# Rescheduling the input-norm square sums and pairing the attention score blocks in a hybrid mixer layer

A Trainium2 kernel in Tile, reviewed for correctness before it was run.

## The reference

~~~python
import math
import jax, jax.numpy as jnp
from jax import lax
import numpy as np
D_MODEL = 1024
BATCH = 1
SEQ = 512
DEPTH = 1
D_SC = 512
SC_KERNEL = 3
D_POOL = 512
POOL_WINDOWS = (2, 4, 8, 16)
N_POOL_GROUPS = 4
POOL_GROUP = D_POOL // N_POOL_GROUPS
POOL_OUT_GROUP = D_MODEL // N_POOL_GROUPS
D_CONF = 512
CONF_KERNEL = 31
N_DIFF_HEADS = 4
DIFF_HEAD_DIM = 64
D_DIFF_QK = N_DIFF_HEADS * 2 * DIFF_HEAD_DIM
D_DIFF_V = N_DIFF_HEADS * 2 * DIFF_HEAD_DIM
Q_BLOCK = 128
N_BRANCHES = 4
N_IN = 3 * D_SC + D_POOL + 2 * D_CONF + 2 * D_DIFF_QK + D_DIFF_V + N_BRANCHES * D_MODEL
D_FF = 2816
FFN_KERNEL = 3
EPS = 1e-6
kernel_name = "hybrid_parallel_gated_mixers"
def rms_norm(x, g):
    xf = x.astype(jnp.float32)
    y = xf * lax.rsqrt(jnp.mean(xf * xf, axis=-1, keepdims=True) + EPS)
    return (y * g.astype(jnp.float32)).astype(x.dtype)
def layer_norm(x, g, b):
    xf = x.astype(jnp.float32)
    mu = jnp.mean(xf, axis=-1, keepdims=True)
    var = jnp.mean(jnp.square(xf - mu), axis=-1, keepdims=True)
    y = (xf - mu) * lax.rsqrt(var + EPS)
    return (y * g.astype(jnp.float32) + b.astype(jnp.float32)).astype(x.dtype)
def causal_dwconv(x, w):
    ksz, ch = w.shape
    rhs = w.astype(x.dtype)[:, None, :]
    return lax.conv_general_dilated(
        x, rhs, window_strides=(1,), padding=[(ksz - 1, 0)],
        dimension_numbers=("NWC", "WIO", "NWC"), feature_group_count=ch)
def pool_mixer(xp, w_pool, scale):
    b, s, _ = xp.shape
    xg = xp.astype(jnp.float32).reshape(b, s, N_POOL_GROUPS, POOL_GROUP)
    cs = jnp.cumsum(xg, axis=1)
    t = jnp.arange(s)
    outs = []
    for g, w in enumerate(POOL_WINDOWS):
        csg = cs[:, :, g]
        lag = jnp.pad(csg, ((0, 0), (w, 0), (0, 0)))[:, :s]
        count = jnp.minimum(t + 1, w).astype(jnp.float32)[None, :, None]
        outs.append((csg - lag) / count - xg[:, :, g])
    pooled = jnp.stack(outs, axis=2).astype(xp.dtype)
    y = jnp.einsum("bsgc,gco->bsgo", pooled, w_pool.astype(xp.dtype))
    return y.reshape(b, s, D_MODEL) * scale.astype(xp.dtype)
def conformer_conv(u, conv_w, conv_b, ln_g, ln_b, w_out):
    a, gate = jnp.split(u, 2, axis=-1)
    y = a * jax.nn.sigmoid(gate)
    y = causal_dwconv(y, conv_w) + conv_b.astype(y.dtype)
    y = layer_norm(y, ln_g, ln_b)
    y = jax.nn.silu(y)
    return y @ w_out.astype(y.dtype)
def diff_attention(q, k, v, q_norm, k_norm, lq1, lk1, lq2, lk2, subln, lam_init):
    b, s, _ = q.shape
    hd = DIFF_HEAD_DIM
    q = rms_norm(q.reshape(b, s, N_DIFF_HEADS, 2, hd), q_norm) * (hd ** -0.5)
    k = rms_norm(k.reshape(b, s, N_DIFF_HEADS, 2, hd), k_norm)
    v = v.reshape(b, s, N_DIFF_HEADS, 2 * hd)
    qt = jnp.transpose(q, (0, 2, 3, 1, 4))
    kt = jnp.transpose(k, (0, 2, 3, 1, 4))
    vt = jnp.transpose(v, (0, 2, 1, 3))
    lam = (jnp.exp(jnp.sum(lq1.astype(jnp.float32) * lk1.astype(jnp.float32)))
           - jnp.exp(jnp.sum(lq2.astype(jnp.float32) * lk2.astype(jnp.float32)))
           + lam_init)
    nb = s // Q_BLOCK
    q_blocks = jnp.moveaxis(qt.reshape(b, N_DIFF_HEADS, 2, nb, Q_BLOCK, hd), 3, 0)
    starts = jnp.arange(nb, dtype=jnp.int32) * Q_BLOCK
    kpos = jnp.arange(s, dtype=jnp.int32)
    def attend(args):
        qb, start = args
        sc = jnp.einsum("bhmqd,bhmkd->bhmqk", qb, kt).astype(jnp.float32)
        qpos = start + jnp.arange(Q_BLOCK, dtype=jnp.int32)
        mask = kpos[None, :] <= qpos[:, None]
        p = jax.nn.softmax(jnp.where(mask, sc, -jnp.inf), axis=-1)
        a = (p[:, :, 0] - lam * p[:, :, 1]).astype(vt.dtype)
        return jnp.einsum("bhqk,bhkv->bhqv", a, vt)
    o = lax.map(attend, (q_blocks, starts))
    o = jnp.transpose(o, (1, 0, 3, 2, 4)).reshape(b, s, N_DIFF_HEADS, 2 * hd)
    o = rms_norm(o, subln) * (1.0 - lam_init)
    return o.reshape(b, s, D_DIFF_V)
def conv_glu_ffn(h, w_up, conv_w, w_down):
    u = causal_dwconv(h @ w_up.astype(h.dtype), conv_w)
    gate, up = jnp.split(u, 2, axis=-1)
    return (jax.nn.silu(gate) * up) @ w_down.astype(h.dtype)
def setup_inputs(seed: int = 0) -> dict:
    key = jax.random.key(seed)
    ks = jax.random.split(key, 32)
    L = DEPTH
    f32 = jnp.float32
    def nrm(k, shape, scale):
        return jax.random.normal(k, shape, f32) * scale
    def gain(k, shape):
        return 1.0 + 0.02 * jax.random.normal(k, shape, f32)
    return {
        "x": nrm(ks[0], (BATCH, SEQ, D_MODEL), 1.0),
        "mix_norm": gain(ks[1], (L, D_MODEL)),
        "w_in": nrm(ks[2], (L, D_MODEL, N_IN), D_MODEL ** -0.5),
        "sc_conv": nrm(ks[3], (L, SC_KERNEL, D_SC), SC_KERNEL ** -0.5),
        "sc_out": nrm(ks[4], (L, D_SC, D_MODEL), D_SC ** -0.5),
        "pool_w": nrm(ks[5], (L, N_POOL_GROUPS, POOL_GROUP, POOL_OUT_GROUP), POOL_GROUP ** -0.5),
        "pool_scale": 1.0 + 0.1 * jax.random.normal(ks[6], (L, D_MODEL), f32),
        "conf_conv": nrm(ks[7], (L, CONF_KERNEL, D_CONF), CONF_KERNEL ** -0.5),
        "conf_conv_b": nrm(ks[8], (L, D_CONF), 0.02),
        "conf_ln_g": gain(ks[9], (L, D_CONF)),
        "conf_ln_b": nrm(ks[10], (L, D_CONF), 0.02),
        "conf_out": nrm(ks[11], (L, D_CONF, D_MODEL), D_CONF ** -0.5),
        "q_norm": gain(ks[12], (L, DIFF_HEAD_DIM)),
        "k_norm": gain(ks[13], (L, DIFF_HEAD_DIM)),
        "lambda_q1": nrm(ks[14], (L, DIFF_HEAD_DIM), 0.1),
        "lambda_k1": nrm(ks[15], (L, DIFF_HEAD_DIM), 0.1),
        "lambda_q2": nrm(ks[16], (L, DIFF_HEAD_DIM), 0.1),
        "lambda_k2": nrm(ks[17], (L, DIFF_HEAD_DIM), 0.1),
        "diff_subln": gain(ks[18], (L, 2 * DIFF_HEAD_DIM)),
        "diff_out": nrm(ks[19], (L, D_DIFF_V, D_MODEL), D_DIFF_V ** -0.5),
        "w_o": nrm(ks[20], (L, D_MODEL, D_MODEL), D_MODEL ** -0.5),
        "ffn_norm": gain(ks[21], (L, D_MODEL)),
        "ffn_up": nrm(ks[22], (L, D_MODEL, 2 * D_FF), D_MODEL ** -0.5),
        "ffn_conv": nrm(ks[23], (L, FFN_KERNEL, 2 * D_FF), FFN_KERNEL ** -0.5),
        "ffn_down": nrm(ks[24], (L, D_FF, D_MODEL), D_FF ** -0.5),
    }
def reference(x, mix_norm, w_in, sc_conv, sc_out, pool_w, pool_scale, conf_conv, conf_conv_b,
              conf_ln_g, conf_ln_b, conf_out, q_norm, k_norm, lambda_q1, lambda_k1, lambda_q2,
              lambda_k2, diff_subln, diff_out, w_o, ffn_norm, ffn_up, ffn_conv, ffn_down):
    b, s, _ = x.shape
    widths = [D_SC, D_SC, D_SC, D_POOL, 2 * D_CONF, D_DIFF_QK, D_DIFF_QK, D_DIFF_V,
              N_BRANCHES * D_MODEL]
    offsets = [int(o) for o in np.cumsum(widths)[:-1]]
    for l in range(DEPTH):
        lam_init = 0.8 - 0.6 * math.exp(-0.3 * l)
        h = rms_norm(x, mix_norm[l])
        z = h @ w_in[l].astype(h.dtype)
        sc_b, sc_c, sc_x, pool_in, conf_in, q, k, v, gate_logits = jnp.split(z, offsets, axis=-1)
        y_sc = (sc_b * causal_dwconv(sc_c * sc_x, sc_conv[l])) @ sc_out[l].astype(h.dtype)
        y_pool = pool_mixer(pool_in, pool_w[l], pool_scale[l])
        y_conf = conformer_conv(conf_in, conf_conv[l], conf_conv_b[l], conf_ln_g[l],
                                conf_ln_b[l], conf_out[l])
        y_diff = diff_attention(q, k, v, q_norm[l], k_norm[l], lambda_q1[l], lambda_k1[l],
                                lambda_q2[l], lambda_k2[l], diff_subln[l], lam_init)
        y_diff = y_diff @ diff_out[l].astype(h.dtype)
        gates = jax.nn.sigmoid(gate_logits.astype(jnp.float32)).reshape(b, s, N_BRANCHES, D_MODEL)
        ys = jnp.stack([y_sc, y_pool, y_conf, y_diff], axis=2)
        merged = jnp.sum(gates.astype(ys.dtype) * ys, axis=2)
        x = x + merged @ w_o[l].astype(h.dtype)
        h2 = rms_norm(x, ffn_norm[l])
        x = x + conv_glu_ffn(h2, ffn_up[l], ffn_conv[l], ffn_down[l])
    return x
_first_inputs = setup_inputs
def setup_inputs(seed=0):
    import zlib
    import numpy as np
    out = dict(_first_inputs(seed))
    spreads = {}
    factors = {'conf_conv_b': 5.331,
     'conf_ln_g': 8.0,
     'conf_ln_b': 8.0,
     'q_norm': 8.0,
     'k_norm': 7.813,
     'lambda_q1': 8.0,
     'diff_subln': 8.0,
     'ffn_norm': 4.487}
    for name, (base, spread) in spreads.items():
        noise = np.random.default_rng([zlib.crc32(name.encode()), seed]).standard_normal(out[name].shape)
        drawn = base * np.exp(spread * noise) if base else spread * noise
        out[name] = __import__('jax').numpy.asarray(drawn.astype(out[name].dtype))
    for name, factor in factors.items():
        out[name] = (out[name] * factor).astype(out[name].dtype)
    return out
_narrow_inputs = setup_inputs
def setup_inputs(seed=0):
    out = dict(_narrow_inputs(seed))
    wider = {'pool_scale': 4.48, 'conf_ln_g': 3.67, 'conf_ln_b': 3.41, 'diff_subln': 3.37}
    for name, times in wider.items():
        mean = out[name].mean()
        out[name] = (mean + times * (out[name] - mean)).astype(out[name].dtype)
    return out
_drawn_inputs = setup_inputs
def setup_inputs(seed=0):
    import zlib
    import numpy as np
    out = dict(_drawn_inputs(seed))
    spreads = {}
    factors = {}
    for name, (base, spread) in spreads.items():
        noise = np.random.default_rng([zlib.crc32(name.encode()), seed]).standard_normal(out[name].shape)
        drawn = base * np.exp(spread * noise) if base else spread * noise
        out[name] = __import__('jax').numpy.asarray(drawn.astype(out[name].dtype))
    for name, factor in factors.items():
        out[name] = (out[name] * factor).astype(out[name].dtype)
    return out
~~~

## The kernel before

This version passed the check below.

~~~python
import math
from contextlib import ExitStack
import concourse.bass as bass
import concourse.tile as tile
from concourse import mybir
from concourse._compat import with_exitstack
from concourse.masks import make_identity
F32 = mybir.dt.float32
F32R = mybir.dt.float32r
AF = mybir.ActivationFunctionType
ALU = mybir.AluOpType
AX = mybir.AxisListType
P = 128
T = 512
D = 1024
KD = D // P
HEADS = 4
HD = 64
DFF = 2816
NP = DFF // P
WINDOWS = (2, 4, 8, 16)
CK = 31
EPS = 1e-6
LAM_INIT = 0.8 - 0.6 * math.exp(0.0)
CW = 1024
TW = T + 16
GW = T + CK - 1
MID = 35
LEAD = 96
TAIL = 120
UPC = CW // P
AHEAD = 2
STEP = 13
TAP0 = 32
TAP1 = 560
VLAG = 8
OLAG = 8
WARM = 8
START = 2
PIECES = 4
PLAG = 8
NLAG = 11
ALAG = 6
HP = 0
RLAG = 6
QLAG = 24
MANUAL = []
LAG = 20
NEG = -1.0e30
COLS = {}
_n = 0
for _name, _w in (
    ("mix_norm", 8), ("ffn_norm", 8), ("sc_conv", 12), ("conf_conv", 4 * CK), ("conf_b", 4),
    ("ln_g", 4), ("ln_b", 4), ("pool_scale", 8), ("q_norm", 1), ("k_norm", 1), ("subln", 1),
    ("lam", 4 * HD), ("ffn_conv", 3 * 2 * NP),
):
    COLS[_name] = _n
    _n += _w
NCOLS = _n
NG = 16
@with_exitstack
def hybrid_layer_kernel(ctx: ExitStack, tc: tile.TileContext, xT: bass.AP, w: bass.AP, cols: bass.AP, out: bass.AP):
    nc = tc.nc
    const = ctx.enter_context(tc.tile_pool(name="const", bufs=1))
    big = ctx.enter_context(tc.tile_pool(name="big", bufs=1))
    wp = ctx.enter_context(tc.tile_pool(name="wp", bufs=3))
    mid = ctx.enter_context(tc.tile_pool(name="mid", bufs=MID))
    tmp = ctx.enter_context(tc.tile_pool(name="tmp", bufs=10))
    wide = ctx.enter_context(tc.tile_pool(name="wide", bufs=4))
    sm = ctx.enter_context(tc.tile_pool(name="sm", bufs=4))
    psum = ctx.enter_context(tc.tile_pool(name="psum", bufs=8, space=bass.MemoryType.PSUM))
    def bank(name):
        return psum.tile([P, T], F32, tag="bank", name=name)
    def t2(name, dt=F32):
        return tmp.tile([P, TW], dt, tag="tmp", name=name)[:, :T]
    def m2(name, dt=F32R):
        return mid.tile([P, T], dt, tag="mid", name=name)
    def padded(name, n, pool=tmp, tag="tmp", width=TW):
        t = pool.tile([P, width], F32, tag=tag, name=name)
        nc.gpsimd.memset(t[:, :n], 0.0)
        return t
    chunks = []
    n_chunks = w.shape[0]
    early = []
    def fetch(c, pieces=1):
        raw = wp.tile([P, CW], F32, tag="raw", name=f"wr{c}", bufs=2)
        for i in range(pieces):
            s = slice(i * CW // pieces, (i + 1) * CW // pieces)
            nc.sync.dma_start(raw[:, s], w[c][:, s])
        return raw
    def load_chunk(pieces=1):
        c = len(chunks)
        raw = early.pop(0) if early else fetch(c)
        hi = wp.tile([P, CW], F32R, tag="whi", name=f"wh{c}", bufs=3)
        lo = wp.tile([P, CW], F32R, tag="wlo", name=f"wl{c}", bufs=3)
        with tc.high_priority(HP):
            for i in range(pieces):
                s = slice(i * CW // pieces, (i + 1) * CW // pieces)
                nc.scalar.copy(hi[:, s], raw[:, s])
                nc.vector.tensor_tensor(out=lo[:, s], in0=raw[:, s], in1=hi[:, s].bitcast(F32), op=ALU.subtract)
        chunks.append((hi, lo))
    events = []
    state = {"unit": 0}
    def at(u, f):
        events.append((u, len(events), f))
        events.sort(key=lambda e: e[:2])
    def after(d, f):
        at(state["unit"] + d, f)
    def unit(width=1):
        u = state["unit"]
        state["unit"] += width
        while events and events[0][0] <= u:
            events.pop(0)[2]()
        c, o = divmod(u, UPC)
        while len(chunks) <= min(c + AHEAD, n_chunks - 1):
            load_chunk()
        s = slice(o * P, (o + width) * P)
        return chunks[c][0][:, s], chunks[c][1][:, s]
    def mm3(ps, a, b, start, stop):
        nc.tensor.matmul(ps, a[0], b[0], start=start, stop=False)
        nc.tensor.matmul(ps, a[0], b[1], start=False, stop=False)
        nc.tensor.matmul(ps, a[1], b[0], start=False, stop=stop)
    def project(ps, act):
        n = len(act)
        for k in range(n):
            mm3(ps, unit(), act[k], k == 0, k == n - 1)
    def project_pair(names, act):
        n = len(act)
        pss = [bank(x) for x in names]
        ws = [[] for _ in names]
        for i, ps in enumerate(pss):
            for k in range(n):
                ws[i].append(unit())
                if k < n - 1:
                    mm3(ps, ws[i][k], act[k], k == 0, False)
        for i, ps in enumerate(pss):
            mm3(ps, ws[i][n - 1], act[n - 1], n == 1, True)
        return pss
    def split(src, name, scale=None, dst=None):
        hi, lo = dst or (m2(name + "h"), m2(name + "l"))
        if scale is None:
            nc.scalar.copy(hi, src)
            nc.vector.tensor_tensor(out=lo, in0=src, in1=hi.bitcast(F32), op=ALU.subtract)
        else:
            nc.scalar.activation(hi, src, AF.Copy, scale=scale)
            nc.vector.scalar_tensor_tensor(
                out=lo, in0=src, scalar=scale, in1=hi.bitcast(F32), op0=ALU.mult, op1=ALU.subtract)
        return hi, lo
    def tsplit(src, name):
        return split(src, name, dst=(t2(name + "h", F32R), t2(name + "l", F32R)))
    gains = const.tile([P, LEAD], F32, name="gains")[:, :NG]
    ones32 = const.tile([P, P], F32, name="ones32")
    ones = const.tile([P, P], F32R, name="ones")
    ident = const.tile([P, P], F32, name="ident")
    total = const.tile([P, T], F32, name="total")
    mask = const.tile([P, T], F32, name="mask")
    rs = const.tile([P, T], F32, name="rs")
    colt = const.tile([P, NCOLS - NG], F32, name="colt")
    def col(name, i=0, n=1):
        o = COLS[name] + i
        return gains[:, o:o + n] if o < NG else colt[:, o - NG:o - NG + n]
    nc.gpsimd.memset(ones32, 1.0)
    nc.scalar.copy(ones, ones32)
    xin = [big.tile([P, 4, T], F32, tag=f"od{i}", name=f"xin{i}") for i in range(2)]
    hs = big.tile([P, KD, 2, T], F32R, name="hs")
    at_ = [big.tile([P, 4, T], F32R, name=f"at{i}") for i in range(2)]
    xt = [xin[k // 4][:, k % 4, :] for k in range(KD)]
    raw = []
    def raw_in(k):
        raw.append(split(xt[k], f"raw{k}", scale=col("mix_norm", k)))
    nc.sync.dma_start(xt[0], xT[0])
    nc.sync.dma_start(gains, cols[:, :NG])
    early.append(fetch(0, 2))
    nc.sync.dma_start(xt[1], xT[1])
    early.append(fetch(1))
    nc.sync.dma_start(xin[0][:, 2:4, :], xT[2:4].rearrange("k p t -> p k t"))
    nc.sync.dma_start(xin[1], xT[4:8].rearrange("k p t -> p k t"))
    zeros = t2("zeros", F32R)
    nc.vector.memset(zeros.bitcast(F32), 0.0)
    warm = psum.tile([P, T], F32, tag="bank", name="warm")
    for i in range(WARM):
        nc.tensor.matmul(warm, zeros[:, :P], zeros, start=True, stop=True)
    def add_square(total, src, first, name, eng=None):
        q = total if first else t2(name)
        nc.scalar.activation(q, src, AF.Square)
        if not first:
            (eng or nc.vector).tensor_tensor(out=total, in0=total, in1=q, op=ALU.add)
    with tc.manual_schedule(engines={mybir.EngineType.Activation, mybir.EngineType.DVE}):
        raw_in(0)
        load_chunk(PIECES)
        raw_in(1)
        load_chunk(2)
        for k in range(2):
            add_square(total, xt[k], k == 0, f"sq{k}", nc.gpsimd)
    nc.sync.dma_start(colt, cols[:, NG:])
    if MANUAL:
        ctx.enter_context(tc.manual_schedule(engines={getattr(mybir.EngineType, e) for e in MANUAL}))
    epsc = const.tile([P, 1], F32, name="epsc")
    nc.gpsimd.memset(epsc, EPS)
    make_identity(nc, ident)
    nc.gpsimd.memset(mask, 0.0)
    nc.gpsimd.affine_select(
        out=mask[:, T - P:], in_=mask[:, T - P:], pattern=[[-1, P]], base=0, channel_multiplier=1,
        compare_op=ALU.is_ge, fill=NEG)
    inv = const.tile([P, 16], F32, name="inv")
    for i in range(15):
        nc.gpsimd.memset(inv[:, i:i + 1], 1.0 / (i + 1))
    half = const.tile([P, 32 + TAIL], F32, name="half")[:, :32]
    nc.gpsimd.memset(half, -0.5)
    def rsqrt(ps, scale, dst, name):
        v = t2(name + "v")
        nc.scalar.activation(v, ps, AF.Identity, scale=scale, bias=epsc)
        s = t2(name + "s")
        nc.scalar.activation(s, v, AF.Ln)
        nc.scalar.activation(dst, s, AF.Exp, scale=-0.5)
        nc.vector.tensor_tensor(out=s, in0=dst, in1=dst, op=ALU.mult)
        nc.vector.scalar_tensor_tensor(out=s, in0=s, scalar=-0.5, in1=v, op0=ALU.mult, op1=ALU.mult)
        nc.vector.scalar_tensor_tensor(out=dst, in0=s, scalar=1.5, in1=dst, op0=ALU.add, op1=ALU.mult)
        return dst
    def rsqrt_small(sums, scale, n, name):
        v = sm.tile([P, 32], F32, tag="rv", name=f"{name}v")
        nc.vector.tensor_scalar(out=v[:, :n], in0=sums, scalar1=scale, scalar2=EPS, op0=ALU.mult, op1=ALU.add)
        r = sm.tile([P, 32], F32, tag="rr", name=f"{name}r")
        nc.gpsimd.tensor_tensor(out=r[:, :n], in0=v[:, :n], in1=half[:, :n], op=ALU.pow)
        return r
    def colsum(total, name):
        a = tsplit(total, name)
        ps = bank(name)
        nc.tensor.matmul(ps, ones, a[0], start=True, stop=False)
        nc.tensor.matmul(ps, ones, a[1], start=False, stop=True)
        return ps
    rsT = const.tile([P, 4], F32, name="rsT")
    rs2T = const.tile([P, 4], F32, name="rs2T")
    glus = [padded(f"glu{j}", CK - 1, wide, "wide", GW) for j in range(4)]
    def conf_glu(j, pa, pg):
        g = t2(f"g{j}")
        nc.vector.tensor_tensor(out=g, in0=pg, in1=rs, op=ALU.mult)
        nc.scalar.activation(g, g, AF.Sigmoid)
        nc.vector.tensor_tensor(out=g, in0=g, in1=rs, op=ALU.mult)
        nc.vector.tensor_tensor(out=glus[j][:, CK - 1:], in0=pa, in1=g, op=ALU.mult)
    first = [bank(f"ca{i}") for i in range(4)]
    def input_norm():
        ps = bank("ss1")
        for t in range(4):
            nc.tensor.matmul(ps[:, t:t + 1], total[:, t * P:(t + 1) * P], ones32[:, :1], start=True, stop=True)
        r = rsqrt_small(ps[:, :4], 1.0 / D, 4, "r1")
        nc.vector.tensor_copy(rsT, r[:, :4])
        nc.vector.scalar_tensor_tensor(
            out=rs2T, in0=rsT, scalar=1.0 / HD, in1=rsT, op0=ALU.mult, op1=ALU.mult)
        after(RLAG, spread_norm)
    def spread_norm():
        pb = bank("rsb")
        for t in range(4):
            nc.tensor.matmul(
                pb[:, t * P:(t + 1) * P], rsT[:, t:t + 1].broadcast_to([P, P]), ident, start=True, stop=True)
        nc.scalar.copy(rs, pb)
        conf_glu(0, *first[:2])
        conf_glu(1, *first[2:])
    for k in range(KD):
        if k >= 2:
            raw_in(k)
            add_square(total, xt[k], k == 0, f"sq{k}", nc.gpsimd)
        for ps in first:
            mm3(ps, unit(), raw[k], k == 0, k == KD - 1)
    input_norm()
    h = []
    def norm(k):
        t = t2(f"hn{k}")
        nc.vector.scalar_tensor_tensor(
            out=t, in0=xt[k], scalar=col("mix_norm", k), in1=rs, op0=ALU.mult, op1=ALU.mult)
        h.append(split(t, f"h{k}", dst=(hs[:, k, 0, :], hs[:, k, 1, :])))
    for j in range(2, 4):
        pa, pg = bank(f"pa{j}"), bank(f"pg{j}")
        project(pa, raw)
        project(pg, raw)
        conf_glu(j, pa, pg)
    for k in range(KD):
        after(NLAG * k, lambda k=k: norm(k))
    acc31 = [None] * 4
    def tap(j, i):
        wc = col("conf_conv", j * CK + i)
        if i == 0:
            acc31[j] = m2(f"cacc{j}", F32)
            nc.vector.tensor_scalar(
                out=acc31[j], in0=glus[j][:, :T], scalar1=wc, scalar2=col("conf_b", j), op0=ALU.mult, op1=ALU.add)
        else:
            nc.vector.scalar_tensor_tensor(
                out=acc31[j], in0=glus[j][:, i:i + T], scalar=wc, in1=acc31[j], op0=ALU.mult, op1=ALU.add)
    def time_major(name):
        pss = [bank(f"{name}{t}") for t in range(4)]
        for k in range(KD):
            wk = unit(4)
            for t in range(4):
                a = (raw[k][0][:, t * P:(t + 1) * P], raw[k][1][:, t * P:(t + 1) * P])
                mm3(pss[t], a, wk, k == 0, k == KD - 1)
        return pss
    def grouped(a):
        return a.rearrange("p (g d) -> p g d", d=HD)
    def qk_norm(name, pss):
        rows = []
        for t in range(4):
            q = t2(f"{name}q{t}")
            nc.scalar.activation(q, pss[t], AF.Square)
            sums = sm.tile([P, 8], F32, tag="sums", name=f"{name}ss{t}")
            nc.vector.tensor_reduce(out=sums, in_=grouped(q), op=ALU.add, axis=AX.X)
            nc.vector.tensor_scalar(
                out=sums, in0=sums, scalar1=rs2T[:, t:t + 1], scalar2=EPS, op0=ALU.mult, op1=ALU.add)
            nc.gpsimd.tensor_tensor(out=sums, in0=sums, in1=half[:, :8], op=ALU.pow)
            rows.append(sums)
        def apply(t):
            n = m2(f"{name}n{t}", F32)
            nc.vector.scalar_tensor_tensor(
                out=grouped(n), in0=grouped(pss[t]), scalar=rsT[:, t:t + 1],
                in1=rows[t].unsqueeze(2).broadcast_to([P, 8, HD]), op0=ALU.mult, op1=ALU.mult)
            rows[t] = n
        for t in range(4):
            after(ALAG + 2 * t, lambda t=t: apply(t))
        return rows
    def qk_heads(name, rows, gain):
        heads = []
        for i in range(HEADS):
            pt = bank(f"{name}T{i}")
            for t in range(4):
                nc.tensor.transpose(pt[:, t * P:(t + 1) * P], rows[t][:, i * P:(i + 1) * P], ident)
            heads.append(split(pt, f"{name}h{i}", scale=gain))
        return heads
    qg = const.tile([P, 1], F32, name="qg")
    nc.vector.tensor_scalar(out=qg, in0=col("q_norm"), scalar1=HD ** -0.5, scalar2=None, op0=ALU.mult)
    og = const.tile([P, 1], F32, name="og")
    nc.vector.tensor_scalar(out=og, in0=col("subln"), scalar1=1.0 - LAM_INIT, scalar2=None, op0=ALU.mult)
    lamt = t2("lamt")[:, :2 * HD].rearrange("p (a d) -> p a d", d=HD)
    lv = col("lam", 0, 4 * HD).rearrange("p (a d) -> p a d", d=HD)
    for i in range(2):
        nc.vector.tensor_tensor(out=lamt[:, i, :], in0=lv[:, 2 * i, :], in1=lv[:, 2 * i + 1, :], op=ALU.mult)
    lam2 = sm.tile([P, 2], F32, tag="lam2", name="lam2")
    nc.vector.tensor_reduce(out=lam2, in_=lamt, op=ALU.add, axis=AX.X)
    lam = const.tile([P, 1], F32, name="lamc")
    taps = [(j, i) for j in range(4) for i in range(CK)]
    u1, u2 = state["unit"] + TAP0, state["unit"] + TAP1
    for n, (j, i) in enumerate(taps):
        at(u1 + (u2 - u1) * n // len(taps), lambda j=j, i=i: tap(j, i))
    qrows = qk_norm("q", time_major("q"))
    qT, kT = [], []
    after(QLAG, lambda: qT.extend(qk_heads("q", qrows, qg)))
    krows = qk_norm("k", time_major("k"))
    after(QLAG, lambda: kT.extend(qk_heads("k", krows, col("k_norm"))))
    vps = time_major("v")
    od = [big.tile([P, HEADS, T], F32R, tag=f"od{i}", name=f"od{i}") for i in range(2)]
    v = [split(vps[t], f"v{t}", scale=rsT[:, t:t + 1]) for t in range(4)]
    nc.scalar.activation(lam2, lam2, AF.Exp)
    nc.vector.tensor_tensor(out=lam, in0=lam2[:, 0:1], in1=lam2[:, 1:2], op=ALU.subtract)
    nc.vector.tensor_scalar(out=lam, in0=lam, scalar1=LAM_INIT, scalar2=None, op0=ALU.add)
    def scores(i, hd):
        n = (i + 1) * P
        qs = slice(i * P, n)
        sc = [bank(f"sc{i}{hd}{m}") for m in range(2)]
        for a, b, s0, s1 in ((0, 0, True, False), (0, 1, False, False), (1, 0, False, True)):
            for m in range(2):
                r = slice(m * HD, (m + 1) * HD)
                nc.tensor.matmul(sc[m][:, :n], qT[hd][a][r, qs], kT[hd][b][r, :n], start=s0, stop=s1)
        st = sm.tile([P, 4], F32, tag="st", name=f"st{i}{hd}")
        ps = []
        for m in range(2):
            p = t2(f"p{i}{hd}{m}")
            nc.vector.tensor_tensor_reduce(
                out=p[:, :n], in0=sc[m][:, :n], in1=mask[:, T - n:], scale=-1.0, scalar=-NEG, op0=ALU.add, op1=ALU.min,
                accum_out=st[:, m:m + 1])
            nc.scalar.activation(
                p[:, :n], p[:, :n], AF.Exp, bias=st[:, m:m + 1], scale=-1.0, accum_out=st[:, 2 + m:3 + m])
            ps.append(p)
        nc.vector.reciprocal(st[:, 2:4], st[:, 2:4])
        nc.vector.tensor_tensor(out=st[:, 3:4], in0=st[:, 3:4], in1=lam, op=ALU.mult)
        nc.scalar.activation(ps[1][:, :n], ps[1][:, :n], AF.Copy, scale=st[:, 3:4])
        nc.vector.scalar_tensor_tensor(
            out=ps[0][:, :n], in0=ps[0][:, :n], scalar=st[:, 2:3], in1=ps[1][:, :n],
            op0=ALU.mult, op1=ALU.subtract)
        after(LAG, lambda: values(i, hd, ps[0]))
    def values(i, hd, a):
        n = (i + 1) * P
        pt = bank(f"aT{i}{hd}")
        for j in range(i + 1):
            js = slice(j * P, (j + 1) * P)
            nc.tensor.transpose(pt[:, js], a[:, js], ident)
        split(pt[:, :n].rearrange("p (j q) -> p j q", q=P), "",
              dst=tuple(x[:, :i + 1, i * P:n] for x in at_))
        if i == 3:
            after(VLAG, lambda: weighted(hd))
    def weighted(hd):
        po = bank(f"o{hd}")
        vs = slice(hd * P, (hd + 1) * P)
        for j in range(4):
            q = slice(j * P, T)
            mm3(po[:, q], (v[j][0][:, vs], v[j][1][:, vs]), (at_[0][:, j, q], at_[1][:, j, q]), j == 0, j == 3)
        q = t2(f"oq{hd}")
        nc.scalar.activation(q, po, AF.Square)
        a = tsplit(q, f"oq{hd}")
        after(OLAG, lambda: head_out(hd, po, a))
    def head_out(hd, po, a):
        ps = bank(f"os{hd}")
        nc.tensor.matmul(ps, ones, a[0], start=True, stop=False)
        nc.tensor.matmul(ps, ones, a[1], start=False, stop=True)
        r = rsqrt(ps, 1.0 / P, t2(f"or{hd}"), f"or{hd}")
        nc.vector.scalar_tensor_tensor(out=r, in0=po, scalar=og, in1=r, op0=ALU.mult, op1=ALU.mult)
        split(r, "", dst=(od[0][:, hd, :], od[1][:, hd, :]))
    u0 = state["unit"] + START
    for n in range(16):
        at(u0 + STEP * n, lambda n=n: scores(n % 4, n // 4))
    ysc = []
    def sc_in(j):
        pc = bank(f"c{j}")
        project(pc, h)
        c = t2(f"cs{j}")
        nc.scalar.copy(c, pc)
        px = bank(f"x{j}")
        project(px, h)
        u = padded(f"u{j}", 2)
        nc.vector.tensor_tensor(out=u[:, 2:2 + T], in0=px, in1=c, op=ALU.mult)
        nc.scalar.activation(c, u[:, 2:2 + T], AF.Copy, scale=col("sc_conv", j * 3 + 2))
        for i in (1, 0):
            nc.vector.scalar_tensor_tensor(
                out=c, in0=u[:, i:i + T], scalar=col("sc_conv", j * 3 + i), in1=c, op0=ALU.mult, op1=ALU.add)
        pb = bank(f"b{j}")
        project(pb, h)
        nc.vector.tensor_tensor(out=c, in0=pb, in1=c, op=ALU.mult)
        ysc.append(split(c, f"ysc{j}"))
    ypool = []
    def pool_in(g):
        win = WINDOWS[g]
        pp = bank(f"pi{g}")
        project(pp, h)
        x = padded(f"px{g}", 16)
        nc.scalar.copy(x[:, 16:16 + T], pp)
        cur, w2 = x, 1
        while w2 < win:
            nxt = tmp.tile([P, TW], F32, tag="tmp", name=f"ps{g}_{w2}")
            lo = 2 * w2 - 1
            nc.gpsimd.tensor_tensor(
                out=nxt[:, lo:16 + T], in0=cur[:, lo:16 + T], in1=cur[:, lo - w2:16 + T - w2], op=ALU.add)
            cur, w2 = nxt, 2 * w2
        after(PLAG, lambda: pool_out(g, win, x, cur))
    def pool_out(g, win, x, cur):
        o = t2(f"po{g}")
        nc.vector.scalar_tensor_tensor(
            out=o, in0=cur[:, 16:16 + T], scalar=1.0 / win, in1=x[:, 16:16 + T], op0=ALU.mult, op1=ALU.subtract)
        n = win - 1
        e = sm.tile([P, 16], F32, tag="edge", name=f"pe{g}")
        nc.vector.tensor_tensor(out=e[:, :n], in0=cur[:, 16:16 + n], in1=inv[:, :n], op=ALU.mult)
        nc.vector.tensor_tensor(out=o[:, :n], in0=e[:, :n], in1=x[:, 16:16 + n], op=ALU.subtract)
        ypool.append(split(o, f"yp{g}"))
    for j in range(4):
        sc_in(j)
    for g in range(4):
        pool_in(g)
    acc = [None] * KD
    merged = []
    def gate(m, name, keep=False):
        pg = bank(f"gt{name}{m}")
        project(pg, h)
        g = m2(f"sg{name}{m}", F32) if keep else t2(f"sg{name}{m}")
        nc.scalar.activation(g, pg, AF.Sigmoid)
        return g
    def merge(m, py, g, scale=None, first=False, last=False):
        o = m2(f"acc{m}", F32) if first else g
        if scale is None:
            nc.vector.tensor_tensor(out=o, in0=py, in1=g, op=ALU.mult)
        else:
            nc.vector.scalar_tensor_tensor(out=o, in0=py, scalar=scale, in1=g, op0=ALU.mult, op1=ALU.mult)
        if first:
            acc[m] = o
        else:
            nc.vector.tensor_tensor(out=acc[m], in0=acc[m], in1=o, op=ALU.add)
        if last:
            merged.append(split(acc[m], f"mg{m}"))
    def mixed(m, name, act):
        py = bank(f"y{name}{m}")
        project(py, act)
        return py
    for m in range(KD):
        py = mixed(m, "s", ysc)
        merge(m, py, gate(m, "s"), first=True)
    for m in range(KD):
        py = mixed(m, "p", [ypool[m // 2]])
        merge(m, py, gate(m, "p"), scale=col("pool_scale", m))
    ydiff = [(od[0][:, i, :], od[1][:, i, :]) for i in range(HEADS)]
    for m in range(KD):
        py = mixed(m, "d", ydiff)
        merge(m, py, gate(m, "d"))
    yconf = []
    gates = []
    def norm_mean():
        t = t2("cm")
        nc.vector.tensor_tensor(out=t, in0=acc31[0], in1=acc31[1], op=ALU.add)
        for j in (2, 3):
            nc.vector.tensor_tensor(out=t, in0=t, in1=acc31[j], op=ALU.add)
        mu = colsum(t, "mu")
        for j in range(4):
            nc.vector.scalar_tensor_tensor(
                out=acc31[j], in0=mu, scalar=-1.0 / 512, in1=acc31[j], op0=ALU.mult, op1=ALU.add)
            add_square(total, acc31[j], j == 0, f"cv{j}")
    def norm_out():
        rl = rsqrt(colsum(total, "var"), 1.0 / 512, t2("rl"), "rl")
        for j in range(4):
            a = acc31[j]
            nc.vector.tensor_tensor(out=a, in0=a, in1=rl, op=ALU.mult)
            nc.scalar.activation(a, a, AF.Silu, scale=col("ln_g", j), bias=col("ln_b", j))
            yconf.append(split(a, f"yc{j}"))
    for m in range(KD):
        if m == 2:
            while events:
                events.pop(0)[2]()
            norm_mean()
        if m == 4:
            norm_out()
        gates.append(gate(m, "c", True))
    for m in range(KD):
        merge(m, mixed(m, "c", yconf), gates[m], last=True)
    x1 = []
    for m in range(KD):
        x1.append(wide.tile([P, GW], F32, tag="wide", name=f"x1{m}")[:, :T] if m < 4 else m2(f"x1{m}", F32))
        nc.sync.dma_start(x1[m], xT[m])
    x2 = []
    def wo_out(m, ps):
        nc.vector.tensor_tensor(out=x1[m], in0=ps, in1=x1[m], op=ALU.add)
        x2.append(split(x1[m], f"x2{m}", scale=col("ffn_norm", m), dst=(hs[:, m, 0, :], hs[:, m, 1, :])))
        add_square(total, x1[m], m == 0, f"sr{m}")
    pss = project_pair(["wo0", "wo1"], merged)
    for m in range(2):
        wo_out(m, pss[m])
    for m in range(2, KD):
        ps = bank(f"wo{m}")
        project(ps, merged)
        wo_out(m, ps)
    acts = []
    def ffn_conv(ps, p, half):
        u = padded(f"f{p}{half}", 2)
        nc.vector.tensor_tensor(out=u[:, 2:2 + T], in0=ps, in1=rs, op=ALU.mult)
        c = t2(f"fc{p}{half}")
        o = (half * NP + p) * 3
        nc.scalar.activation(c, u[:, 2:2 + T], AF.Copy, scale=col("ffn_conv", o + 2))
        for i in (1, 0):
            nc.vector.scalar_tensor_tensor(
                out=c, in0=u[:, i:i + T], scalar=col("ffn_conv", o + i), in1=c, op0=ALU.mult, op1=ALU.add)
        return c
    for p in range(NP):
        if p == 0:
            pss = project_pair(["fg0", "fu0"], x2)
            rsqrt(colsum(total, "ss2"), 1.0 / D, rs, "r2")
        else:
            pss = [bank(f"fg{p}"), bank(f"fu{p}")]
            for ps in pss:
                project(ps, x2)
        g = ffn_conv(pss[0], p, 0)
        nc.scalar.activation(g, g, AF.Silu)
        u = ffn_conv(pss[1], p, 1)
        nc.vector.tensor_tensor(out=g, in0=g, in1=u, op=ALU.mult)
        home = od if p < 4 else at_ if p < 8 else None
        dst = home and (home[0][:, p % 4, :], home[1][:, p % 4, :])
        acts.append(split(g, f"a{p}", dst=dst))
    for m in range(KD):
        ps = bank(f"dn{m}")
        project(ps, acts)
        o = t2(f"out{m}")
        for c in (slice(0, T),) if m < KD - 1 else (slice(0, T // 2), slice(T // 2, T)):
            nc.vector.tensor_tensor(out=o[:, c], in0=ps[:, c], in1=x1[m][:, c], op=ALU.add)
            nc.sync.dma_start(out[m][:, c], o[:, c])
def _layout(x, mix_norm, w_in, sc_conv, sc_out, pool_w, pool_scale, conf_conv, conf_conv_b, conf_ln_g, conf_ln_b,
            conf_out, q_norm, k_norm, lambda_q1, lambda_k1, lambda_q2, lambda_k2, diff_subln, diff_out, w_o,
            ffn_norm, ffn_up, ffn_conv, ffn_down):
    import numpy as np
    f = np.float32
    xT = np.ascontiguousarray(np.asarray(x, f)[0].T.reshape(KD, P, T))
    def blocks(a):
        a = np.asarray(a, f)
        return a.reshape(a.shape[0] // P, P, a.shape[1] // P, P)
    w_in = np.asarray(w_in, f)[0]
    win = blocks(w_in)
    so, co, do, wo = (blocks(np.asarray(a, f)[0]) for a in (sc_out, conf_out, diff_out, w_o))
    up, dn = blocks(np.asarray(ffn_up, f)[0]), blocks(np.asarray(ffn_down, f)[0])
    pw = np.asarray(pool_w, f)[0]
    parts = []
    def tile_of(b, m):
        parts.extend(b[k, :, m, :] for k in range(b.shape[0]))
    for k in range(KD):
        parts.extend(win[k, :, m, :] for m in (16, 20, 17, 21))
    for j in range(2, 4):
        tile_of(win, 16 + j)
        tile_of(win, 20 + j)
    for c0 in (3072, 3584, 4096):
        parts.extend(w_in[k * P:(k + 1) * P, c0:c0 + 512] for k in range(KD))
    for j in range(4):
        for base in (4, 8, 0):
            tile_of(win, base + j)
    for g in range(4):
        tile_of(win, 12 + g)
    for br, outs in ((0, so), (1, None), (3, do), (2, None)):
        for m in range(KD):
            if br == 2:
                tile_of(win, 36 + br * 8 + m)
                continue
            if outs is None:
                parts.append(pw[m // 2][:, (m % 2) * P:(m % 2 + 1) * P])
            else:
                tile_of(outs, m)
            tile_of(win, 36 + br * 8 + m)
    for m in range(KD):
        tile_of(co, m)
    for m in range(KD):
        tile_of(wo, m)
    for p in range(NP):
        tile_of(up, p)
        tile_of(up, NP + p)
    for m in range(KD):
        tile_of(dn, m)
    stream = np.concatenate(parts, axis=1)
    w = np.ascontiguousarray(stream.reshape(P, -1, CW).transpose(1, 0, 2))
    def chan(v):
        v = np.asarray(v, f)
        return v.reshape(-1, P).T
    def taps(c):
        c = np.asarray(c, f)[0]
        return c.reshape(c.shape[0], -1, P).transpose(2, 1, 0).reshape(P, -1)
    def twice(v):
        v = np.asarray(v, f)[0]
        return np.concatenate([v, v])[:, None]
    lam = np.concatenate([np.asarray(a, f)[0] for a in (lambda_q1, lambda_k1, lambda_q2, lambda_k2)])
    cols = np.concatenate([
        chan(mix_norm), chan(ffn_norm), taps(sc_conv), taps(conf_conv), chan(conf_conv_b), chan(conf_ln_g),
        chan(conf_ln_b), chan(pool_scale), twice(q_norm), twice(k_norm), chan(diff_subln),
        np.broadcast_to(lam, (P, lam.size)), taps(ffn_conv)], axis=1)
    return {"xT": xT, "w": w, "cols": np.ascontiguousarray(cols)}
def kernel(**inputs):
    import numpy as np
    import concourse.bacc as bacc
    from concourse.bass_utils import run_bass_kernel_spmd
    arrays = _layout(**inputs)
    nc = bacc.Bacc("TRN2", target_bir_lowering=False, num_devices=1)
    args = [
        nc.dram_tensor(n, a.shape, mybir.dt.from_np(a.dtype), kind="ExternalInput").ap() for n, a in arrays.items()]
    args.append(nc.dram_tensor("outT", (KD, P, T), F32, kind="ExternalOutput").ap())
    with tile.TileContext(nc) as tc:
        hybrid_layer_kernel(tc, *args)
    r = run_bass_kernel_spmd(nc, [arrays], core_ids=[0])
    o = np.asarray(r.results[0]["outT"])
    return np.ascontiguousarray(o.reshape(D, T).T)[None]
~~~

## The change

The squares that feed the first RMS norm leave the start-up section and the GpSimd adds. They become queued events, one every four weight units starting at unit 8, with the adds on VectorE and `input_norm` queued behind them. Attention score blocks are issued two at a time: four PSUM banks are filled by back-to-back matmuls and then both softmaxes run, so TensorE gets a longer burst and the softmax chains of two blocks can overlap. The arithmetic is meant to stay the same.

~~~diff
--- before.py
+++ after.py
@@ -41,8 +41,10 @@
 PLAG = 8
 NLAG = 11
 ALAG = 6
 HP = 0
+SQ0 = 8
+SQS = 4
 RLAG = 6
 QLAG = 24
 MANUAL = []
 LAG = 20
@@ -189,10 +191,8 @@
         raw_in(0)
         load_chunk(PIECES)
         raw_in(1)
         load_chunk(2)
-        for k in range(2):
-            add_square(total, xt[k], k == 0, f"sq{k}", nc.gpsimd)
     nc.sync.dma_start(colt, cols[:, NG:])
     if MANUAL:
         ctx.enter_context(tc.manual_schedule(engines={getattr(mybir.EngineType, e) for e in MANUAL}))
     epsc = const.tile([P, 1], F32, name="epsc")
@@ -256,14 +256,15 @@
         nc.scalar.copy(rs, pb)
         conf_glu(0, *first[:2])
         conf_glu(1, *first[2:])
     for k in range(KD):
+        at(SQ0 + SQS * k, lambda k=k: add_square(total, xt[k], k == 0, f"sq{k}"))
+    at(SQ0 + SQS * KD, input_norm)
+    for k in range(KD):
         if k >= 2:
             raw_in(k)
-            add_square(total, xt[k], k == 0, f"sq{k}", nc.gpsimd)
         for ps in first:
             mm3(ps, unit(), raw[k], k == 0, k == KD - 1)
-    input_norm()
     h = []
     def norm(k):
         t = t2(f"hn{k}")
         nc.vector.scalar_tensor_tensor(
@@ -349,16 +350,23 @@
     v = [split(vps[t], f"v{t}", scale=rsT[:, t:t + 1]) for t in range(4)]
     nc.scalar.activation(lam2, lam2, AF.Exp)
     nc.vector.tensor_tensor(out=lam, in0=lam2[:, 0:1], in1=lam2[:, 1:2], op=ALU.subtract)
     nc.vector.tensor_scalar(out=lam, in0=lam, scalar1=LAM_INIT, scalar2=None, op0=ALU.add)
-    def scores(i, hd):
+    def scores(*pair):
+        banks = [[bank(f"sc{i}{hd}{m}") for m in range(2)] for i, hd in pair]
+        for (i, hd), sc in zip(pair, banks):
+            score_matmuls(i, hd, sc)
+        for (i, hd), sc in zip(pair, banks):
+            softmax(i, hd, sc)
+    def score_matmuls(i, hd, sc):
         n = (i + 1) * P
         qs = slice(i * P, n)
-        sc = [bank(f"sc{i}{hd}{m}") for m in range(2)]
         for a, b, s0, s1 in ((0, 0, True, False), (0, 1, False, False), (1, 0, False, True)):
             for m in range(2):
                 r = slice(m * HD, (m + 1) * HD)
                 nc.tensor.matmul(sc[m][:, :n], qT[hd][a][r, qs], kT[hd][b][r, :n], start=s0, stop=s1)
+    def softmax(i, hd, sc):
+        n = (i + 1) * P
         st = sm.tile([P, 4], F32, tag="st", name=f"st{i}{hd}")
         ps = []
         for m in range(2):
             p = t2(f"p{i}{hd}{m}")
@@ -402,10 +410,10 @@
         r = rsqrt(ps, 1.0 / P, t2(f"or{hd}"), f"or{hd}")
         nc.vector.scalar_tensor_tensor(out=r, in0=po, scalar=og, in1=r, op0=ALU.mult, op1=ALU.mult)
         split(r, "", dst=(od[0][:, hd, :], od[1][:, hd, :]))
     u0 = state["unit"] + START
-    for n in range(16):
-        at(u0 + STEP * n, lambda n=n: scores(n % 4, n // 4))
+    for n in range(8):
+        at(u0 + 2 * STEP * n, lambda n=n: scores((2 * n % 4, n // 2), (2 * n % 4 + 1, n // 2)))
     ysc = []
     def sc_in(j):
         pc = bank(f"c{j}")
         project(pc, h)
~~~

## The check

The check is the build for the chip, then a run in the instruction-level simulator with its race detector on. The run must end, and the outputs must be finite and agree with the reference within bounds. The ways it can end:

A. it passes
B. a data race: two accesses to the same memory (SBUF, PSUM or DRAM) that nothing orders, a PSUM bank conflict among them
C. a semaphore race: a wait that different increments can meet, or an increment or clear that is not ordered with a wait and can change what the wait sees
D. deadlock or hang: instructions wait on each other for ever, whether the build finds the cycle, the simulator stops, or the run times out
E. NaN or inf turns up in an output or on the way
F. wrong values: finite, but they differ from the reference by more than the check allows
G. a read of memory that was never written or still holds another tile's data, or an access out of bounds
H. the build refuses the kernel: no space, an operand or instruction that the hardware rules do not allow, or a check of the builder such as low-precision accumulation
I. the chip stops the program with an error

## The review, before the run

Riskiest first: whether `rs` is written in program order before its first reader, now that the norm is an event.

**Norm timing.** The first loop consumes units 0 to 31 (8 x 4). `at(SQ0 + SQS * k, ...)` places square k at unit 8+4k, so squares 0 to 5 fire inside that loop. Squares 6 and 7 fire at 32 and 36, inside `project(pa, raw)` for j=2. `input_norm` fires at 40, the first unit of `project(pg, raw)`.

`unit()` advances `state["unit"]` before running events, so `after(RLAG, spread_norm)` gives 41+6 = 47. Units 40 to 47 belong to that `pg`, so `spread_norm` fires in its last `unit()` call. `conf_glu(2, pa, pg)` comes right after and reads `rs`. The order holds, but with no spare unit: one more and `rs` would be read unwritten. This place deserves the least trust.

`rsT` and `rs2T` are written at unit 40. Their later readers (`qk_norm`, the `v` split) start at unit 96. `norm(k)` starts at 64.

**`total`.** Square 0 writes it on ScalarE. Squares 1 to 7 add on VectorE in k order, then the fp32 matmuls read it. The lambda binds `k=k`, and `k == 0` is evaluated on that bound value. Tile orders the accesses. The sum order is unchanged.

**`xt`.** It shares tags `od0`/`od1` with `od`. Its last read is `norm(7)` near unit 141; `od` is first written by `head_out(0)` at 227. Safe.

**PSUM in the start phase.** The four `first` banks now live until unit 47. With `pa2`, `ss1`, `pg2` and `rsb` the total is at most 8 even if `ss1` is counted as still held. Its last read precedes `rsb` in program order, so 7 are really live.

**PSUM in attention.** Each pair takes four banks, all read for the last time inside the same event. Pairs fire at 162+26n, that is 162 to 344. The main stream holds one bank in `sc_in` and `pool_in`, and two (`py`, `pg`) in the gated branch. `po` lives over 218–227, 270–279, 322–331 and 374–383, so no pair falls inside. The peak is 6 of 8. Slots are taken at first write in code order, so no cycle over banks arises.

**`tmp`, 10 slots.** The two `ps[0]` tiles of a pair live 21 units, and pairs are 26 apart. The worst point is after unit 271: pool group 0 holds `x` and `cur` (2), the pair from 266 holds 2, `weighted(1)` from 270 holds its two split halves, and `pool_in(1)` needs 3 at once. That is 9. `pool_out(0)` at 272 also reaches 9. It fits.

**`st` and `mid`.** `st` is transient within one softmax (4 slots). The changed code allocates nothing from `mid`.

**Pair indexing.** `(2 * n % 4, n // 2), (2 * n % 4 + 1, n // 2)` gives (0,h),(1,h), then (2,h),(3,h), which covers all 16 blocks. `softmax` redefines `n` and no longer needs `qs`; its closure binds `i`, `hd` and `ps` per call.

**`at_` reuse between heads.** `values(2)` and `values(3)` of head 0 fire at 209, `weighted(0)` at 218, and head 1's first `values` at 235. All blocks are written before the read, and the read precedes the overwrite. Each later head repeats this 52 units on. The last `head_out` is at 383, before the diff branch starts at 456.

**Event ties.** The two `values` of a pair share a unit. Either order would work, since `weighted` comes at least eight units later.

**Accumulation.** Every `sc[m]` has its own bank and its own `start=True`. The two 64-row tiles write different banks, as before. The PSUM page of the Trainium skill makes the bank the unit that a start flag clears, so the interleaved `project` sums are untouched.

**Start-up block.** `manual_schedule` only loses instructions; the two `early` fetches still match the two `load_chunk` calls.

**Rules and numerics.** No new instruction form or dtype appears. The VectorE add has both inputs starting at partition 0. No SBUF tile is enlarged.

Chances: A 92, B 1, C 1, D 2, E 0.5, F 1, G 1, H 1, I 0.5.

Forecast: A

## The result

The version passed the check.

## An earlier try

An earlier version of this change read memory that it had not written, or went out of bounds:

~~~text
RuntimeError: Attempt to read data for sbuf tensor rs_85 (id: 12) accessed memory that's uninitialized
~~~

From that version to this one:

~~~diff
--- before.py
+++ after.py
@@ -42,7 +42,7 @@
 NLAG = 11
 ALAG = 6
 HP = 0
-SQ0 = 12
+SQ0 = 8
 SQS = 4
 RLAG = 6
 QLAG = 24
~~~

## Which parts matter

Each of these was run through the same check:

- the change without its part at lines 193 to 194 (from `for k in range(2):`) of the kernel before: passed the check
- the change without its part at lines 260 to 265 (from `if k >= 2:`) of the kernel before: read memory that it had not written, or went out of bounds ("RuntimeError: Attempt to read data for sbuf tensor total_83 (id: 10) accessed memory that's uninitialized")

## Why

**The order of `rs`.** This is the tightest place, and the earlier try decides it. The first loop consumes units 0 to 31. For j=2, `project(pa, raw)` takes units 32 to 39 and `project(pg, raw)` takes 40 to 47. Then `conf_glu(j, pa, pg)` reads `rs`.

`unit()` runs `state["unit"] += width` before it fires events, so an event that fires at unit u in a call of width 1, as here, and calls `after(d, f)` queues f for u+1+d. With `SQ0 = 8`, `at(SQ0 + SQS * KD, input_norm)` is unit 40, and `after(RLAG, spread_norm)` is 41+6 = 47. The last `unit()` call of that `pg` fires `spread_norm`, whose `nc.scalar.copy(rs, pb)` therefore comes before `conf_glu` in code order. Tile then orders write and read.

With `SQ0 = 12` the norm falls at unit 44 and `spread_norm` at 51, inside the j=3 `pa` and after `conf_glu(2, ...)` in code order. That version stopped on uninitialised `rs_85`. By the same count `SQ0 = 9` or `RLAG = 7` would place `spread_norm` at 48 and break the same read (not run). There is no spare unit.

**The first write of `total`.** Square 0 fires at unit 8 with `k == 0` true, so `q = total if first else t2(name)` makes ScalarE write all of `total`. Squares 1 to 7 add to it at units 12 to 36, and `input_norm` reads it at 40.

The runs with a part left out fit this. With the start-up squares kept, the check passed: the event for k=0 writes `total` afresh, so the early sums are discarded and nothing is counted twice. With the old loop part kept and the start-up squares gone, the run stopped on uninitialised `total_83`. There the GpSimd add for k=2 comes before unit 8 is consumed, so no square 0 precedes it, whether or not the queued events are present. Removing the start-up squares thus needs the loop edit; keeping them is harmless.

**PSUM banks at the start.** The four `first` banks are held until `conf_glu(0, *first[:2])` and `conf_glu(1, *first[2:])`, which now run at unit 47. With `pa2`, `pg2`, `ss1` and `rsb` the most that can be counted is eight, the size of the pool. `ss1` is finished with before `rsb` is written. One more live bank in this stretch would leave no margin.

**Paired scores.** `banks` takes four banks, `score_matmuls` writes each with its own `start=True`, and `softmax` reads all four within the same event. The surrounding stream holds at most two more. Pairs lie `2 * STEP` = 26 units apart, and `values` comes 21 units after its pair, so the two `ps[0]` tiles of a pair are released before the next pair. The `tmp` count peaks at 9 of 10.

The index expressions cover all sixteen (i, head) blocks. For each head, `weighted` comes 9 units after the `values` events of blocks 2 and 3 and before the next head overwrites `at_`. A shorter gap between pairs or a larger `LAG`, enough to make two pairs overlap, could use up the `tmp` margin (not run).

**What is not settled.** No run isolates the pairing of scores. It stands on the passing run and on the counts above. The bank and `tmp` peaks were counted in code order; no tool reported them.

## On a chip

No chip run is shown, and nothing shown measures whether the new schedule is faster. The Trainium skill, "SBUF — State Buffer", says that a Vector instruction with two SBUF inputs contends with a GpSimd instruction that reads SBUF; the moved adds have two SBUF inputs, so they can wait on GpSimd or hold it up. That bears on time, not on values.

## The review in hindsight

The forecast was right, and the step that decided it was the unit count for `rs`. The review noticed that `unit()` advances the counter before firing events, got 47 for `spread_norm`, and set that against the last unit of the j=2 `pg`.

It also said that with "one more" unit `rs` would be read unwritten, and called this the place that deserves the least trust. The earlier try, four units later, failed on exactly that read.

The review checked that square 0 initialises `total` through `k == 0`, which the run with the start-up squares kept supports. It did not say that removing the start-up squares depends on removing the old GpSimd adds in the loop. That dependence lies between parts of the change and is no fault in the version reviewed.

No real flaw shows in the counts of banks, `tmp` slots or `at_` reuse, though no run isolates them.

## What to carry to other kernels

When straight-line code becomes queued events, compute the exact slot at which each producer fires, including whether the counter moves before or after the callbacks, and compare it with the first consumer that is still in line. Here four units of delay moved the write of `rs` behind its reader and the simulator reported an uninitialised read. When an accumulator's initialising write moves, check that every add left in the old place still comes after it; a repeated initialisation discards whatever was added before it, so check that every such term is added again afterwards, as it is here.
